# A change to a kernel

A Trainium2 kernel in Tile. Each change is traced through the code before it is run; then its result is given, and at the end why.

## The inputs

From the reference program:

~~~python
D_MODEL = 1024
BATCH = 1
SEQ = 512
DEPTH = 1
CHUNK = 64
A_HEADS = D_MODEL // 128
A_HEAD_DIM = 64
A_LEFT_CHUNKS = 8
A_BAND = A_LEFT_CHUNKS + 1
A_MAX_REL = 128
B_HEADS = D_MODEL // 128
B_Q_LORA = D_MODEL // 4
B_KV_LORA = D_MODEL // 8
B_NOPE = 64
B_ROPE = 32
B_V_DIM = 64
B_QK_DIM = B_NOPE + B_ROPE
ROPE_THETA = 10000.0
Q_BLOCK = 128
A_WIDTH = A_HEADS * A_HEAD_DIM
B_WIDTH = B_HEADS * B_V_DIM
D_MIX = A_WIDTH + B_WIDTH
IN_COLS = 3 * A_WIDTH + B_Q_LORA + B_KV_LORA + B_ROPE
D_FF = ((8 * D_MODEL // 3 + 127) // 128) * 128
EPS = 1e-6
NEG_INF = -1e30
CONV_WIDTH = D_MODEL // 2
RWKV_WIDTH = D_MODEL - CONV_WIDTH
RWKV_HEAD = 64
RWKV_HEADS = RWKV_WIDTH // RWKV_HEAD
CONV_K = 31
DECAY_LORA = 64
A_LORA = 64
GATE_LORA = 160
D_FF_2 = 2816
FFN_CONV_K = 3
N_RWKV_IN = 3 * RWKV_WIDTH + DECAY_LORA + A_LORA + GATE_LORA
N_IN = 2 * CONV_WIDTH + N_RWKV_IN
RMS_EPS = 1e-6
LN_EPS = 1e-5
LNX_EPS = 64e-5
_drawn_inputs = setup_inputs
def setup_inputs(seed=0):
    out = dict(first_inputs(seed))
    for name, value in second_inputs(seed + 1).items():
        if name != "x":
            out[name + "_2"] = value
    return out
def setup_inputs(seed=0):
    import zlib
    import numpy as np
    out = dict(_drawn_inputs(seed))
    spreads = {}
    factors = {'mix_norm': 4.59,
     'a_q_norm': 8.0,
     'a_k_norm': 8.0,
     'b_q_lat_norm': 8.0,
     'b_kv_lat_norm': 7.97,
     'b_q_nope_norm': 8.0,
     'b_q_rope_norm': 8.0,
     'b_k_nope_norm': 8.0,
     'b_k_rope_norm': 8.0,
     'ffn2_norm': 2.696,
     'mix_pre_g_2': 2.737,
     'mix_post_g_2': 3.769,
     'conv_dw_b_2': 7.093,
     'conv_ln_g_2': 15.96,
     'conv_ln_b_2': 37.096,
     'w2_2': 5.873,
     'k_k_2': 39.82,
     'k_a_2': 3.992,
     'lnx_g_2': 18.68,
     'lnx_b_2': 50.85,
     'ffn_pre_g_2': 2.869,
     'ffn_post_g_2': 4.144,
     'ffn_dw_b_2': 7.506}
    for name, (base, spread) in spreads.items():
        noise = np.random.default_rng([zlib.crc32(name.encode()), seed]).standard_normal(out[name].shape)
        drawn = base * np.exp(spread * noise) if base else spread * noise
        out[name] = __import__('jax').numpy.asarray(drawn.astype(out[name].dtype))
    for name, factor in factors.items():
        out[name] = (out[name] * factor).astype(out[name].dtype)
    return out
~~~

## The kernel

This version passes the check below. Parts that the changes do not touch are left out, as marked.

~~~python
import math
from contextlib import ExitStack, contextmanager
import numpy as np
import concourse.bacc as bacc
import concourse.bass as bass
import concourse.tile as tile
from concourse import mybir
from concourse.bass_utils import run_bass_kernel_spmd
F32 = mybir.dt.float32
F32R = mybir.dt.float32r
U32 = mybir.dt.uint32
AF = mybir.ActivationFunctionType
ALU = mybir.AluOpType
AX = mybir.AxisListType
PSUM = bass.MemoryType.PSUM
P = 128
T = 512
D = 1024
KD = D // P
FF = 2816
MF = FF // P
NH = 8
BIG = 1.0e30
def _cols(v, n=None):
    v = np.asarray(v).reshape(-1)
    k = -(-v.size // P)
    if v.size != k * P:
        v = np.concatenate([v, np.zeros(k * P - v.size, v.dtype)])
    return v.reshape(k, P).T
def _wtiles(w):
    k, m = w.shape
    return np.ascontiguousarray(w.reshape(k // P, P, m // P, P).transpose(2, 1, 0, 3))
# ... lines 33 to 93 left out
    tri = [(same & (i2[:, None] <= i2[None, :])).astype(f), (same & (i2[:, None] < i2[None, :])).astype(f)]
# ... lines 95 to 115 left out
LATE = ("mean256", "mean128", "blkB", "rot", "cos", "sin", "hide", "tri", "masks", "below")
# ... lines 117 to 157 left out
def _spans(parts):
    at, o = {}, 0
    for n, v in parts:
        at[n] = (o, o + v.shape[1])
        o += v.shape[1]
    return at
def pipe(n, *stages):
    out = []
    for t in range(n + len(stages) - 1):
        for s in reversed(range(len(stages))):
            if 0 <= t - s < n:
                cost, f = stages[s]
                out.append((cost, lambda f=f, u=t - s: f(u)))
    return out
def weave(*streams):
    total = [sum(c for c, _ in s) or 1.0 for s in streams]
    done, at = [0.0] * len(streams), [0] * len(streams)
    while True:
        left = [i for i, s in enumerate(streams) if at[i] < len(s)]
        if not left:
            return
        i = min(left, key=lambda i: (done[i] + 0.5 * streams[i][at[i]][0]) / total[i])
        cost, f = streams[i][at[i]]
        at[i] += 1
        done[i] += cost
        f()
class Net:
    def __init__(self, ctx, tc, A, out, vec_at, cst_at, dbg=None):
# ... lines 186 to 189 left out
        pool = lambda n, b=1, **k: ctx.enter_context(tc.tile_pool(name=n, bufs=b, **k))
        self.pc = pool("const")
# ... lines 192 to 194 left out
        self.ps = pool("ps", 8, space=PSUM)
# ... lines 196 to 201 left out
        for k in range(KD):
            t = self.px.tile([P, T], F32, tag=f"x{k}", name=f"x{k}")
            (nc.sync if k % 2 == 0 else nc.scalar).dma_start(t, A["x"][k * P : (k + 1) * P, :])
            self.x.append(t)
        self.vec = self.pc.tile([P, nv], F32, tag="vec", name="vec")
        nc.gpsimd.dma_start(self.vec, A["vec"])
        self.cst = self.pc.tile([P, ncst], F32, tag="cst", name="cst")
        nc.gpsimd.dma_start(self.cst, A["cst"][:, :ncst])
        self.eps = {}
        for e in (0.0, 1e-12, 1e-6, 1e-5, 64e-5):
            t = self.pc.tile([P, 1], F32, tag=f"eps{e}", name="eps")
            nc.vector.memset(t, e)
            self.eps[e] = t
    def v(self, name, j=None, n=1):
        a, b = self.vec_at[name]
        return self.vec[:, a:b] if j is None else self.vec[:, a + j : a + j + n]
    def c(self, name):
        a, b = self.cst_at[name]
        return self.cst[:, a:b]
    def bank(self, dt=F32):
        self.n += 1
        return self.ps.tile([P, T], dt, tag="ps", name=f"ps{self.n}")
    @contextmanager
    def phase(self, name, third=True):
        with self.tc.tile_pool(name=name, bufs=1) as p:
            self.pt = p
            self.slots = self.slots[:2] + ([(p, 2)] if third else [])
            yield p
    def late(self, pool, name, tag):
        a, b = self.cst_at[name]
        t = pool.tile([P, b - a], F32, tag=tag, name=name)
        self.nc.gpsimd.dma_start(t, self.A["cst"][:, a:b])
        return t
    def acc(self):
        self.n += 1
        return self.px.tile([P, T], F32, tag="acc", name=f"acc{self.n}", bufs=3)
    def tmp(self, tag, bufs=2, shape=(P, T), dt=F32):
        self.n += 1
        return self.pt.tile(list(shape), dt, tag=tag, name=f"{tag}{self.n}", bufs=bufs)
    def mm(self, *a, **k):
        self.nc.tensor.matmul(*a, **k)
    def weights(self, src, n, keep=None):
        nc = self.nc
        self.n += 1
        if keep is not None:
            pool, tags = keep
            raw, hi, lo = (
                pool.tile([P, n], dt, tag=t, name=f"{t}_w{self.n}") for t, dt in zip(tags, (F32, F32R, F32R))
# ... lines 250 to 253 left out
        raw, hi, lo = (
            pool.tile([P, D], dt, tag=f"{t}{k}", name=f"{t}_{self.n}") for t, dt in (("raw", F32), ("whi", F32R), ("wlo", F32R))
        )
        return self.split_weights(raw, hi, lo, src, n)
    def split_weights(self, raw, hi, lo, src, n):
        nc = self.nc
        nc.sync.dma_start(raw[:, :n], src)
        nc.scalar.copy(hi[:, :n], raw[:, :n])
        nc.vector.tensor_sub(lo[:, :n], raw[:, :n], hi[:, :n].bitcast(F32))
        return hi, lo
    def halves(self, hi, lo, src):
        self.nc.scalar.copy(hi, src)
        self.nc.vector.tensor_sub(lo, src, hi.bitcast(F32))
    def mm3(self, ps, w, x, start, stop):
        (wh, wl), (xh, xl) = w, x
        self.mm(ps, wh, xh, start=start, stop=False)
        self.mm(ps, wh, xl, start=False, stop=False)
        self.mm(ps, wl, xh, start=False, stop=stop)
    def dense(self, ps, src, x, m=P):
        for _, f in self.dense_steps(lambda: ps, src, x, m=m):
            f()
    def dense_steps(self, bank, src, x, after=None, m=P, split=8):
# ... lines 276 to 291 left out
    def group(self, src, n, x, afters):
        ps = [self.bank() for _ in range(n)]
        nk = len(x)
        for k in range(nk):
            wh, wl = self.weights(src[k], n * P)
            for m in range(n):
                s = slice(m * P, m * P + P)
                self.mm3(ps[m], (wh[:, s], wl[:, s]), x[k], k == 0, k == nk - 1)
        for p, after in zip(ps, afters):
            after(p)
    def add_square(self, acc, x, first, gain=1.0):
        nc = self.nc
        if first:
            nc.scalar.activation(acc, x, AF.Square, scale=gain)
        else:
            self.n += 1
            s = self.px.tile([P, T], F32, tag="sq", name=f"sq{self.n}", bufs=1)
            nc.scalar.activation(s, x, AF.Square, scale=gain)
            nc.vector.tensor_add(acc, acc, s)
    def rstd(self, acc, mat, r, eps=1e-6, rows=P):
        nc = self.nc
        ps = self.bank()
        self.mm(ps[:rows], mat[:rows, :rows], acc[:rows], start=True, stop=True)
        self.nrsqrt(r[:rows], ps[:rows], acc[:rows], eps)
    def nrsqrt(self, r, v, t, eps):
        nc = self.nc
        e = self.eps[eps][: r.shape[0]]
        nc.scalar.activation(r, v, AF.Ln, bias=e)
        nc.scalar.activation(r, r, AF.Exp, scale=-0.5)
        nc.scalar.activation(t, r, AF.Square, scale=math.sqrt(0.5))
        nc.vector.scalar_tensor_tensor(t, v, e, t, op0=ALU.add, op1=ALU.mult)
        nc.vector.scalar_tensor_tensor(r, t, -1.5, r, op0=ALU.add, op1=ALU.mult)
    def log_exp(self):
        self.tc.keep_in_program_order(self.nc.scalar.preload_act_table_set("natural_log_exp_and_others"))
    def gained(self, gain):
        nc = self.nc
        out = []
        for k in range(KD):
            hi = self.px.tile([P, T], F32R, tag=f"xh{k}", name=f"xh{k}_{self.n}")
            lo = self.px.tile([P, T], F32R, tag=f"xl{k}", name=f"xl{k}_{self.n}")
            self.n += 1
            g = gain(k)
            nc.scalar.activation(hi, self.x[k], AF.Copy, scale=g)
            nc.vector.scalar_tensor_tensor(lo, self.x[k], g, hi.bitcast(F32), op0=ALU.mult, op1=ALU.subtract)
            out.append((hi, lo))
        return out
    def stats(self):
        acc = self.acc()
        for k in range(KD):
            self.add_square(acc, self.x[k], k == 0)
        return acc
    def swiglu(self, acc, gname, gu, down, new2=None, side=()):
# ... lines 344 to 346 left out
        with self.phase("h", False) as ph:
# ... lines 348 to 351 left out
            for m in range(MF):
# ... lines 353 to 361 left out
                hi = ph.tile([P, T], F32R, tag=f"hh{m}", name=f"hh{m}_{self.n}")
                lo = ph.tile([P, T], F32R, tag=f"hl{m}", name=f"hl{m}_{self.n}")
# ... lines 364 to 378 left out
    def attention(self, acc):
        nc, A = self.nc, self.A
        new = self.acc()
        with self.phase("att", False) as pa:
            tile_ = lambda shape, tag, dt=F32, bufs=1: pa.tile(list(shape), dt, tag=tag, name=f"{tag}_{self._n()}", bufs=bufs)
# ... lines 384 to 387 left out
            def token_stats():
                ps = self.bank()
                for i in range(4):
                    self.mm(ps[:, i : i + 1], acc[:, i * P : (i + 1) * P], self.c("mean")[:, 0:1], start=True, stop=True)
                nc.vector.tensor_copy(rt[:, 4:8], ps[:, :4])
                self.nrsqrt(rt[:, 0:4], rt[:, 4:8], rt[:, 8:12], 1e-6)
                nc.vector.tensor_scalar_mul(rt[:, 0:4], rt[:, 0:4], -1.0)
                self.rstd(acc, self.c("mean"), r)
# ... lines 396 to 401 left out
            R = slice(64, 96)
            def norm_head(src, sq, gain, out, mat, rows):
                rr = self.tmp("rr")
                self.rstd(sq, mat, rr, rows=rows)
                nc.vector.scalar_tensor_tensor(out, src[:rows], gain[:rows], rr[:rows], op0=ALU.mult, op1=ALU.mult)
            def squared(src, rows=P):
                sq = self.tmp("sqa", 4)
                nc.scalar.activation(sq[:rows], src[:rows], AF.Square)
                return sq
            def rotate(x, out):
                ps = self.bank()
                self.mm(ps[:96], rot[:96, :96], x[:96], start=True, stop=True)
                t = self.tmp("hn", 1)
                nc.vector.tensor_mul(t[R], ps[R], sin[R])
                nc.vector.tensor_mul(out, x[R], cos[R])
                nc.vector.tensor_add(out, out, t[R])
            lat, sqs = {}, {}
            def lat_done(j):
                def f(ps):
                    lat[j] = tile_([P, T], f"kb{4 + j}")
                    nc.vector.tensor_mul(lat[j], ps, r)
                    if j == 1:
                        self.add_square(sqs[0], lat[1], False)
                    else:
                        sqs[j] = squared(lat[j])
                return f
            def latent(js, mat, gname, tags):
                rr = self.tmp("rr")
                self.rstd(sqs[js[0]], mat, rr)
                o = []
                for j, t in enumerate(js):
                    t = lat[t]
                    nc.vector.scalar_tensor_tensor(t, t, self.v(gname, j), rr, op0=ALU.mult, op1=ALU.mult)
                    hi, lo = (tile_([P, T], tags[2 * j + n], F32R) for n in range(2))
                    self.halves(hi, lo, t)
                    o.append((hi, lo))
                return o
# ... lines 439 to 459 left out
            def b_key(h):
                ps = self.bank()
                s = slice(h % 4 * P, (h % 4 + 1) * P)
                self.mm3(ps, [w[:, s] for w in st["wk", h // 4]], st["ck"][0], True, True)
                kb[h] = ps, squared(ps, 64)
            def b_key_norm(h):
                ps, sq = kb[h]
                kb[h] = t = tile_([P, T], f"kb{h}")
                norm_head(ps, sq, gq[:, 2:3], t[:64], blkB, 64)
                nc.scalar.copy(t[R], kr[R])
            def b_query(h):
                if h % 4 == 0:
                    st["wq"] = self.weights(A["w_uq"][h // 4], 768, (pa, ("wr", "wqh", "wql")))
                ps = self.bank()
                for k in range(2):
                    s = slice(k * 384 + h % 4 * 96, k * 384 + h % 4 * 96 + 96)
                    self.mm3(ps[:96], [w[:, s] for w in st["wq"]], st["cq"][k], k == 0, k == 1)
                qb[h] = ps, squared(ps, 96)
            def b_query_norm(h):
                ps, sq = qb[h]
                qb[h] = t = tile_([P, T], f"qb{h}")
                norm_head(ps, sq, gq[:, 1:2], t[:96], blkB, 96)
# ... lines 482 to 496 left out
            def a_done(j):
                def f(ps):
                    qka[j] = tile_([P, T], f"qa{j}")
                    nc.vector.tensor_mul(qka[j], ps, r)
                    sqs["a", j] = squared(qka[j])
                return f
            def a_norm(j):
                t = qka[j]
                norm_head(t, sqs["a", j], gq[:, 0:1] if j < 4 else self.v("ak"), t, self.c("blkm"), P)
# ... lines 506 to 509 left out
            def key_rot():
                rotate(st["kp"], kr[R])
            def key_rope():
                st["kp"] = lat[3]
                norm_head(lat[3], sqs[3], self.v("bk"), lat[3][:96], blkB, 96)
            def set_ck():
                st["ck"] = latent([2], mean128, "kvlat", ["pt4", "pt5"])
            def set_cq():
                st["cq"] = latent([0, 1], mean256, "qlat", ["pt0", "pt1", "pt2", "pt3"])
            l3, l2, l0, l1 = (lats(j) for j in (3, 2, 0, 1))
            weave(
                l3[:1] + one(1.0, token_stats) + l3[1:] + l2 + one(0.9, key_rope) + l0 + one(0.9, set_ck)
                + one(0.9, key_rot) + l1
            )
            weave(
                [(2.6, lambda k=k: a_values(k)) for k in range(8)] + a_proj,
                one(2.6, b_values) + one(0.9, set_cq)
                + pipe(NH, (0.65, b_key), (0.86, b_key_norm))
                + pipe(NH, (1.3, b_query), (0.86, b_query_norm), (0.86, lambda h: rotate(qb[h], qb[h][R]))),
            )
            a_norm(7)
            os_ = []
            for j in range(8):
                hi = self.px.tile([P, T], F32R, tag=f"xh{j}", name=f"oh{j}")
                lo = self.px.tile([P, T], F32R, tag=f"xl{j}", name=f"ol{j}")
# ... lines 535 to 537 left out
            def scores(u):
# ... lines 539 to 549 left out
                for i in range(4):
# ... lines 551 to 557 left out
                    )
                    nc.scalar.activation(e[:, :n], e[:, :n], AF.Exp, bias=mx[:, 0:1], scale=-1.0, accum_out=mx[:, 1:2])
                    nc.vector.reciprocal(mx[:, 2:3], mx[:, 1:2])
                    nc.vector.tensor_scalar_mul(e[:, :n], e[:, :n], mx[:, 2:3])
            def transposes(u):
                pts[u] = [tile_([P, T], f"pt{4 * (u % 2) + j}") for j in range(4)]
                e = dict(es)
                for j in range(4):
                    ps = self.bank()
                    for i in range(j, 4):
                        nc.tensor.transpose(ps[:, i * P : (i + 1) * P], e[i][:, j * P : (j + 1) * P], self.c("ident"))
                    nc.scalar.copy(pts[u][j][:, j * P :], ps[:, j * P :])
            def values(u):
                h = u % NH
                f, rows = h // 2, slice((h % 2) * 64, (h % 2) * 64 + 64)
                v = (vb if u < NH else va)[:, :, f * P : (f + 1) * P]
                po = self.bank()
                for j in range(4):
                    self.mm(po[:, j * P :], v[:, j, :], pts[u][j][:, j * P :], start=j == 0, stop=j == 3)
                hi, lo = os_[4 + f if u < NH else f]
                self.halves(hi[rows], lo[rows], po[rows])
            weave(pipe(2 * NH, (2.1, scores), (1.1, transposes), (2.1, values)))
            for m in range(KD):
                ps = self.bank()
                self.dense(ps, A["w_out"][m], os_[4:] + os_[:4])
                nc.vector.tensor_add(self.x[m], self.x[m], ps)
                self.add_square(new, self.x[m], m == 0)
        return new
    def modulation(self):
        nc, A = self.nc, self.A
        pm = self.px
        sc = self.pc.tile([P, KD], F32, tag="silu_c", name="silu_c")
        self.mod = self.pc.tile([P, 48], F32, tag="mod", name="mod")
        st = {}
        def start():
            nc.scalar.activation(sc, self.v("c"), AF.Silu)
        def rows(g, k):
            raw = self.pt.tile([P, D], F32, tag="ada", name=f"ada{g}_{k}", bufs=2)
            nc.gpsimd.dma_start(raw, A["ada_w"][g, k])
            if k == 0:
                st[g] = self.pt.tile([P, D], F32, tag="adas", name=f"adas{g}")
                nc.vector.tensor_scalar_mul(st[g], raw, sc[:, 0:1])
            else:
                nc.vector.scalar_tensor_tensor(st[g], raw, sc[:, k : k + 1], st[g], op0=ALU.mult, op1=ALU.add)
        def total(g):
            ps = self.bank()
            for j in range(8):
                self.mm(ps[:, j : j + 1], st[g][:, j * P : (j + 1) * P], self.c("ones")[:, 0:1], start=True, stop=True)
            o = slice(g * 8, g * 8 + 8)
            nc.vector.tensor_add(self.mod[:, o], ps[:, :8], self.v("ada_b")[:, o])
# ... lines 608 to 611 left out
    def columns(self, n):
        self.n += 1
        return self.pc.tile([P, n], F32, tag=f"col{self.n}", name=f"col{self.n}")
    def mixer(self, acc1, acc2, stop):
# ... lines 616 to 627 left out
        nc.vector.scalar_tensor_tensor(ngt, self.mod[:, 16:24], -1.0, self.v("mpost"), op0=ALU.mult, op1=ALU.mult)
        dp = self.pd
        dB = dp.tile([P, 32, 64], F32, tag="dB", name="dB")
        dT = dp.tile([4, 32, 32, 32], F32, tag="dT", name="dT")
        dX = dp.tile([4, 32, 32, 32], F32, tag="dX", name="dX")
        dY = dp.tile([KD, P, T], F32, tag="dY", name="dY")
        C = math.exp(-0.5)
        item = lambda c, f, *a: [(c, lambda: f(*a))]
        HR = lambda h: slice((h % 2) * 64, (h % 2) * 64 + 64)
        xt_ = lambda k: self.px.tile([P, T], F32, tag=f"x{k}", name=f"x{k}_{self._n()}")
        with self.tc.tile_pool(name="mix", bufs=1) as pb:
            keep = lambda shape, tag, dt=F32: pb.tile(list(shape), dt, tag=tag, name=f"{tag}_{self._n()}")
            ra = [keep([P, 2, T], f"ra{f}") for f in range(4)]
            kb = [keep([P, 2, T], f"kb{f}") for f in range(4)]
            bv = [keep([P, T], f"bv{f}") for f in range(4)]
            us = [keep([P, T + 30], f"u{j}") for j in range(4)]
            gd = [keep([P, T], f"gd{j}") for j in range(2)]
            pc = keep([P, 4, 8], "pc")
            vt = keep([P, 4, T], "vt")
            syy = keep([P, T], "syy")
            cv, solved = {}, []
            def conv(j, t):
                w, src = self.v("dww", j * 31 + t), us[j][:, t : t + T]
                if t == 0:
                    cv[j] = xt_(4 + j)
                    with self.tc.issue_after(solved[0]):
                        nc.vector.tensor_scalar(cv[j], src, w, self.v("dwb", j), op0=ALU.mult, op1=ALU.add)
                else:
                    nc.vector.scalar_tensor_tensor(cv[j], src, w, cv[j], op0=ALU.mult, op1=ALU.add)
            taps = lambda j: [(0.65, lambda t=t: conv(j, t)) for t in range(31)]
            with self.phase("mixa", False) as pa:
                tile_ = lambda shape, tag, dt=F32, bufs=1: pa.tile(list(shape), dt, tag=tag, name=f"{tag}_{self._n()}", bufs=bufs)
                tri = self.late(pa, "tri", "tri")
                below = self.late(pa, "below", "below")
                self.log_exp()
# ... lines 663 to 675 left out
                self.nrsqrt(rr, ps, t1, 1e-12)
                xs = self.modulated(fgs, rr, 0, lambda: tile_([P, T], "rf", bufs=2))
                def residual():
                    r1, t = tile_([P, T], "m"), tile_([P, T], "rn")
                    self.rstd(acc1, self.c("mean"), r1)
                    ps = self.bank()
                    self.mm(ps, self.c("mean"), acc2, start=True, stop=True)
                    nc.scalar.activation(t, r1, AF.Square)
                    nc.vector.tensor_mul(syy, t, ps)
                    for k in range(KD):
                        y = self.x[k]
                        nc.vector.scalar_tensor_tensor(y, y, nfg[:, k : k + 1], r1, op0=ALU.mult, op1=ALU.mult)
                        nc.gpsimd.dma_start(dY[k], y)
                def shifted(j, out):
                    def f(ps):
                        mu = self.v("mu", j)
                        nc.scalar.activation(out, ps, AF.Copy, scale=mu1[:, j : j + 1])
                        nc.vector.scalar_tensor_tensor(
                            out[:, 1:], ps[:, : T - 1], mu, out[:, 1:], op0=ALU.mult, op1=ALU.add
                        )
                    return f
                def dense(j, after):
                    return self.dense_steps(self.bank, A["w_in2"][j - 6], xs, after, split=4)
                st = {}
                kf, af = [None] * 4, [None] * 4
                stok = [tile_([P, T], f"s{i}") for i in range(4)]
                def rates(i):
                    if i == 0:
                        nc.scalar.activation(wt[:64], wa[:64], AF.Tanh)
                    ps = self.bank()
                    self.mm(ps, wt[:65, i * P : (i + 1) * P], w2[:65], start=True, stop=True)
                    nc.scalar.activation(stok[i], ps, AF.Sigmoid)
                def gates(f):
                    ps = self.bank()
                    self.mm(ps, a2[64:, f * P : (f + 1) * P], wa[64:], start=True, stop=True)
                    af[f] = xt_(4 + f)
                    nc.scalar.activation(af[f], ps, AF.Sigmoid, bias=self.v("a0", f))
                def keynorm(f):
                    sq = tile_([P, T], "sq", bufs=2)
                    nc.scalar.activation(sq, kf[f], AF.Square, scale=self.v("kk", f))
                    ps = self.bank()
                    self.mm(ps, self.c("blk"), sq, start=True, stop=True)
                    m = tile_([P, T], "m")
                    nc.vector.tensor_scalar_max(m, ps, 1e-24)
                    rn = tile_([P, T], "rn")
                    self.nrsqrt(rn, m, sq, 0.0)
                    kk = tile_([P, T], "kk", bufs=2)
                    nc.vector.scalar_tensor_tensor(kk, kf[f], nkk[:, f : f + 1], rn, op0=ALU.mult, op1=ALU.mult)
                    st["kk", f] = kk
                def decay(f, g):
                    fs = slice(f * P, (f + 1) * P)
                    if g == 0:
                        st["dec", f] = [tile_([P, T], n, bufs=2) for n in ("dp", "dm", "di")]
                    ex = st["dec", f]
                    ps = self.bank()
                    for i in range(2):
                        self.mm(ps[:, i * 256 : i * 256 + 256], stok[2 * g + i][:, fs], tri, start=True, stop=True)
                    v = ps.rearrange("p (i n t) -> p i n t", i=2, n=2)
                    for e, n, sgn in ((0, 0, -C), (1, 1, -C), (2, 0, C)):
                        o = ex[e][:, g * 256 : g * 256 + 256].rearrange("p (i t) -> p i t", i=2)
                        nc.scalar.activation(o, v[:, :, n, :], AF.Exp, scale=sgn)
                    if g == 1:
                        nc.scalar.copy(pc[:, f, :], ex[0].rearrange("p (c t) -> p c t", c=8)[:, :, 63])
                def products(f):
                    dp_, dm, di = st["dec", f]
                    kk, a, k = st["kk", f], af[f], kf[f]
                    nc.vector.tensor_mul(ra[f][:, 1, :], kk, dm)
                    nc.vector.scalar_tensor_tensor(kk, a, -1.0, kk, op0=ALU.mult, op1=ALU.mult)
                    nc.vector.tensor_mul(kb[f][:, 1, :], kk, di)
                    nc.vector.tensor_scalar(a, a, self.v("ka", f), ka1[:, f : f + 1], op0=ALU.mult, op1=ALU.add)
                    nc.vector.tensor_mul(k, k, a)
                    nc.vector.tensor_mul(kb[f][:, 0, :], k, di)
                def lower(f):
                    b = tile_([P, 8, 64], "B", bufs=2)
                    for hh in range(2):
                        R = slice(hh * 64, hh * 64 + 64)
                        ps = self.bank()
                        for c in range(8):
                            ct, q = slice(c * 64, c * 64 + 64), c % 2 * 64
                            o = ps[q : q + 64, c // 2 * 64 : c // 2 * 64 + 64]
                            self.mm(o, ra[f][R, 1, ct], kb[f][R, 1, ct], start=True, stop=True)
                        bc = below.unsqueeze(1).broadcast_to([P, 4, 64])
                        pv = ps[:, :256].rearrange("p (i s) -> p i s", i=4)
                        nc.vector.tensor_mul(b[:, hh * 4 : hh * 4 + 4, :], pv, bc)
                    nc.sync.dma_start(dB[:, f * 8 : f * 8 + 8, :], b)
                def reads(f):
                    rf = st["r", f]
                    s = tile_([P, T], "sq", bufs=2)
                    nc.vector.scalar_tensor_tensor(s, rf, self.v("rk", f), kf[f], op0=ALU.mult, op1=ALU.mult)
                    ps = self.bank()
                    self.mm(ps, self.c("blk"), s, start=True, stop=True)
                    nc.vector.tensor_mul(ra[f][:, 0, :], rf, st["dec", f][0])
                    nc.scalar.copy(bv[f], ps)
                def solve_start():
                    st["Bs"] = b = tile_([P, 32, 32], "Bs")
                    for g in range(4):
                        G, c = slice(g * 32, g * 32 + 32), g % 2 * 32
                        nc.sync.dma_start(b[G], dB[G, :, c : c + 32].rearrange("r u c -> u r c"))
                    st["Ts"] = t = tile_([P, 32, 32], "Ts")
                    nc.gpsimd.memset(t, 0.0)
                    nc.gpsimd.memset(t.rearrange("p r c -> p (r c)")[:, ::33], 1.0)
                def solve_step(i):
                    b, t = st["Bs"], st["Ts"]
                    n, c = 31 - i, i + 1
                    tm = tile_([P, 256], "Tm")
                    o = tm[:, : n * c].rearrange("p (r c) -> p r c", r=n)
                    nc.vector.tensor_mul(
                        o, b[:, i + 1 :, i : i + 1].broadcast_to([P, n, c]), t[:, i : i + 1, :c].broadcast_to([P, n, c])
                    )
                    ins = nc.vector.tensor_add(t[:, i + 1 :, :c], t[:, i + 1 :, :c], o)
                    if i == 30:
                        solved.append(ins.ins)
                def solve_end():
                    t = st["Ts"]
                    x = tile_([P, 32, 32], "Bs")
                    nc.scalar.copy(x, t.rearrange("p r c -> p c r"))
                    nc.sync.dma_start(dT.rearrange("b u r c -> (b u) r c"), t)
                    nc.sync.dma_start(dX.rearrange("b u r c -> (b u) r c"), x)
                def k_done(f):
                    def g(ps):
                        kf[f] = xt_(f)
                        shifted(1 + f, kf[f])(ps)
                    return g
                def r_done(f):
                    def g(ps):
                        st["r", f] = tile_([P, T], f"r{f}")
                        shifted(5 + f, st["r", f])(ps)
                    return g
                def v_done(f):
                    def g(ps):
                        st["v", f] = tile_([P, T], "rf", bufs=2)
                        shifted(9 + f, st["v", f])(ps)
                    return g
                def v_turn(f):
                    v = st["v", f]
                    ps = self.bank()
                    for i in range(4):
                        nc.tensor.transpose(ps[:, i * P : (i + 1) * P], v[:, i * P : (i + 1) * P], self.c("ident"))
                    nc.scalar.copy(vt[:, :, f * P : (f + 1) * P], ps.rearrange("p (i c) -> p i c", i=4))
                    nc.vector.tensor_mul(bv[f], bv[f], v)
                def u_done(j):
                    def g(ps):
                        nc.scalar.copy(us[j][:, 30:], ps)
                    return g
                def ug_done(j):
                    def g(ps):
                        s = tile_([P, T], "sq", bufs=2)
                        nc.scalar.activation(s, ps, AF.Sigmoid)
                        nc.vector.tensor_mul(us[j][:, 30:], us[j][:, 30:], s)
                    return g
                def gd_done(j):
                    def g(ps):
                        shifted(13 + j, gd[j])(ps)
                        nc.scalar.activation(gd[j], gd[j], AF.Sigmoid)
                    return g
                self.group(A["w_in2k"], 6, xs, [shifted(0, wa)] + [k_done(f) for f in range(4)] + [r_done(0)])
                chain = lambda f: (
                    item(0.9, keynorm, f) + item(0.9, decay, f, 0) + item(0.9, decay, f, 1) + item(0.1, products, f)
                    + item(1.8, lower, f) + item(0.9, reads, f)
                )
                uv = lambda j: dense(15 + j, u_done(j)) + dense(19 + j, ug_done(j))
                rv = lambda f: dense(9 + f, v_done(f))
                weave(
                    dense(6, r_done(1)) + dense(7, r_done(2)) + dense(8, r_done(3)) + uv(0),
                    item(0.1, residual) + sum([item(0.9, rates, i) + item(0.9, gates, i) for i in range(4)], []) + chain(0),
                )
                weave(uv(1) + uv(2), chain(1) + chain(2) + chain(3))
                weave(
                    uv(3) + sum([rv(f) + item(0.5, v_turn, f) for f in range(4)], [])
                    + dense(13, gd_done(0)) + dense(14, gd_done(1)),
                    item(0.4, solve_start) + sum([item(0.4, solve_step, i) for i in range(31)], []) + item(1, solve_end),
                )
            conv_rest = taps(0) + taps(1) + taps(2) + taps(3)
            return self.scan(ra, kb, bv, vt, gd, pc, syy, cv, conv_rest, (ncg, nlg, ngt), (dB, dT, dX, dY), stop)
    def modulated(self, g, r, at, scratch):
        nc = self.nc
        out = []
        for k in range(KD):
            hi = self.px.tile([P, T], F32R, tag=f"xh{k}", name=f"xh{k}_{self._n()}")
            lo = self.px.tile([P, T], F32R, tag=f"xl{k}", name=f"xl{k}_{self._n()}")
            t, sh = scratch(), self.mod[:, at + k : at + k + 1]
            nc.vector.scalar_tensor_tensor(t, self.x[k], g[:, k : k + 1], r, op0=ALU.mult, op1=ALU.mult)
            nc.scalar.activation(hi, t, AF.Identity, bias=sh)
            nc.vector.scalar_tensor_tensor(lo, t, sh, hi.bitcast(F32), op0=ALU.add, op1=ALU.subtract)
            out.append((hi, lo))
        return out
    def scan(self, ra, kb, bv, vt, gd, pc, syy, cv, conv_rest, gains, scratch, stop):
        nc, A = self.nc, self.A
        ncg, nlg, ngt = gains
        dB, dT, dX, dY = scratch
        item = lambda c, f, *a: [(c, lambda: f(*a))]
        HR = lambda h: slice((h % 2) * 64, (h % 2) * 64 + 64)
        CR = lambda c: slice((c % 2) * 64, (c % 2) * 64 + 64)
        HS = lambda h: slice(h * 64, h * 64 + 64)
        with self.phase("mixb", False) as pa:
            tile_ = lambda shape, tag, dt=F32, bufs=1: pa.tile(list(shape), dt, tag=tag, name=f"{tag}_{self._n()}", bufs=bufs)
            xt_ = lambda k: self.px.tile([P, T], F32, tag=f"x{k}", name=f"x{k}_{self._n()}")
# ... lines 873 to 881 left out
            for q in range(2):
                R = slice(q * 64, q * 64 + 64)
                nc.vector.tensor_copy(pcm[R, :, :, q], pc[R].rearrange("p f c -> p c f"))
            os_ = []
            for j in range(8):
                hi = self.px.tile([P, T], F32R, tag=f"xh{j}", name=f"oh{j}_{self._n()}")
                lo = self.px.tile([P, T], F32R, tag=f"xl{j}", name=f"ol{j}_{self._n()}")
                os_.append((hi, lo))
            st = {}
            def conv_mean():
                ps = self.bank()
                for j in range(4):
                    self.mm(ps, self.c("mean512"), cv[j], start=j == 0, stop=j == 3)
                for j in range(4):
                    nc.vector.tensor_sub(cv[j], cv[j], ps)
            def conv_rstd():
                ps = self.bank()
                sq = None
                for j in range(4):
                    sq = tile_([P, T], "ys", bufs=2)
                    nc.scalar.activation(sq, cv[j], AF.Square)
                    self.mm(ps, self.c("mean512"), sq, start=j == 0, stop=j == 3)
                st["cr"] = tile_([P, T], "yr", bufs=2)
                self.nrsqrt(st["cr"], ps, sq, 1e-5)
            def conv_out(j):
                t = cv[j]
                nc.vector.scalar_tensor_tensor(t, t, ncg[:, j : j + 1], st["cr"], op0=ALU.mult, op1=ALU.mult)
                nc.scalar.activation(t, t, AF.Silu, bias=self.v("clb", j))
                self.halves(*os_[j], t)
            def load(i):
                u = lambda d: d.rearrange("t (h i) s -> t h i s", i=4)[:, :, i, :]
                for q in range(2):
                    r = slice(64 * q + 32, 64 * q + 64)
                    nc.sync.dma_start(bo[r, :, :32], u(dB)[r, :, :32])
                for t, d in ((tt, dT), (xt, dX)):
                    for g in range(4):
                        c = g % 2 * 32
                        src = d[g].rearrange("(h i) r c -> r h i c", i=4)[:, :, i, :]
                        nc.sync.dma_start(t[g * 32 : g * 32 + 32, :, c : c + 32], src)
            def turn(i, n, tag):
                ps = self.bank()
                for f in range(4):
                    nc.tensor.transpose(ps[:, f * P : (f + 1) * P], kb[f][:, n, i * P : (i + 1) * P], self.c("ident"))
                st[tag, i] = t = tile_([P, T], tag, bufs=2)
                nc.scalar.copy(t, ps)
            def scores(i, n):
                ps = self.bank()
                sc = tile_([P, 2, 192], f"sc{n}", bufs=2)
                for m in range(2):
                    h = n % 2 + 4 * (n // 2) + 2 * m
                    f, R = h // 2, HR(h)
                    for c in (2 * i, 2 * i + 1):
                        ct, o = slice(c * 64, c * 64 + 64), ps[CR(c), m * 192 : m * 192 + 192]
                        self.mm(o[:, :128].rearrange("p (n t) -> p n t", n=2), kb[f][R, 0, ct], ra[f][R, :, ct], start=True, stop=True)
                        self.mm(o[:, 128:], kb[f][R, 1, ct], ra[f][R, 0, ct], start=True, stop=True)
                    st["sc", i, h] = sc[:, m]
                nc.vector.tensor_mul(sc.rearrange("p m t -> p (m t)"), ps[:, :384], masks)
            def inverse1(i):
                ps = self.bank()
                for h in range(NH):
                    for R in (slice(0, 64), slice(64, 128)):
                        self.mm(ps[R, HS(h)], bo[R, h, :], xt[R, h, :], start=True, stop=True)
                st["z", i] = z = tile_([P, T], "z")
                nc.scalar.copy(z, ps)
            def inverse2(i):
                ps = self.bank()
                for h in range(NH):
                    for R in (slice(0, 64), slice(64, 128)):
                        self.mm(ps[R, HS(h)], tt[R, h, :], st["z", i][R, HS(h)], start=True, stop=True)
                st["x64", i] = x = tile_([P, T], "x64", bufs=2)
                nc.vector.tensor_add(x, xt.rearrange("p h t -> p (h t)"), ps)
            def step1(c):
# ... lines 954 to 960 left out
                if c:
                    for f in range(4):
                        a = ra[f][:, 1, c * 64 : c * 64 + 64]
                        self.mm(ps[R, f * P : (f + 1) * P], a, st["S", c][:, f], start=False, stop=f == 3, skip_group_check=True)
                nc.scalar.copy(st["z1", i][R], ps[R])
            def step2(c):
                i, R = c // 2, CR(c)
                ps = self.bank()
                for h in range(NH):
                    self.mm(ps[R, HS(h)], st["x64", i][R, HS(h)], st["z1", i][R, HS(h)], start=True, stop=True)
                nc.scalar.copy(st["un", i][R], ps[R])
            def step3(c):
                i, R = c // 2, CR(c)
# ... lines 974 to 976 left out
                for n, x in (("kt", vt[R, i]), ("bt", st["un", i][R])):
                    for f in range(4):
                        fs = slice(f * P, (f + 1) * P)
                        self.mm(ps[:, fs], st[n, i][R, fs], x[:, fs], start=n == "kt" and f == 0, stop=n == "bt" and f == 3, skip_group_check=True)
                S = tile_([P, 4, P], "S", bufs=4)
                pv = ps.rearrange("p (f i) -> p f i", f=4)
# ... lines 983 to 990 left out
            def read(c):
# ... lines 992 to 994 left out
                for h in range(NH):
# ... lines 996 to 998 left out
                    if c:
                        self.mm(o, st["S", c][:, f, HR(h)], ra[f][:, 0, ct], start=False, stop=False)
                    self.mm(o, st["un", i][R, HS(h)], sc[R, 128:], start=False, stop=True)
                if c % 2 == 0:
                    st["y", i] = tile_([P, 4, P], "y", bufs=2)
                nc.scalar.copy(st["y", i][:, :, R], ps[:, :256].rearrange("p (f t) -> p f t", f=4))
            def norm1(i):
                y = st["y", i].rearrange("p f t -> p (f t)")
                ps = self.bank()
                self.mm(ps, self.c("blkm"), y, start=True, stop=True)
                nc.vector.tensor_sub(y, y, ps)
                st["sq", i] = sq = tile_([P, T], "ys", bufs=2)
                nc.scalar.activation(sq, y, AF.Square)
            def norm2(i):
                y4, sq = st["y", i], st["sq", i]
                rr = tile_([P, T], "yr", bufs=2)
                self.rstd(sq, self.c("blkm"), rr, 64e-5)
                y = y4.rearrange("p f t -> p (f t)")
                nc.vector.tensor_mul(y, y, rr)
            def norm3(i):
                y4, ti = st["y", i], slice(i * P, (i + 1) * P)
                pg = self.bank()
                for f in range(4):
                    fs = slice(f * P, (f + 1) * P)
                    self.mm(pg[:, fs], g2[:, fs], gd[0][:, ti], start=True, stop=False)
                    self.mm(pg[:, fs], g2b[:, fs], gd[1][:32, ti], start=False, stop=True)
                for f in range(4):
                    fs, y = slice(f * P, (f + 1) * P), y4[:, f, :]
                    nc.vector.scalar_tensor_tensor(y, y, nlg[:, f : f + 1], bv[f][:, ti], op0=ALU.mult, op1=ALU.add)
                    nc.vector.scalar_tensor_tensor(y, y, self.v("lnxb", f), pg[:, fs], op0=ALU.add, op1=ALU.mult)
                    self.halves(os_[4 + f][0][:, ti], os_[4 + f][1][:, ti], y)
            self.log_exp()
            prep = lambda i: (
                item(0.1, load, i) + item(0.5, turn, i, 0, "kt") + item(0.5, turn, i, 1, "bt")
                + sum([item(1.3, scores, i, n) for n in range(4)], []) + item(1.7, inverse1, i) + item(1.7, inverse2, i)
            )
            seq = lambda i: sum([item(1.7, step1, c) + item(0.9, step2, c) + item(1.7, step3, c) for c in (2 * i, 2 * i + 1)], [])
            post = lambda i: (
                item(2.6, read, 2 * i) + item(2.6, read, 2 * i + 1) + item(0.9, norm1, i) + item(0.9, norm2, i) + item(1.8, norm3, i)
            )
            n = len(conv_rest)
            cut = lambda a: conv_rest[n * a // 5 : n * (a + 1) // 5]
            weave(prep(0), cut(0))
            for i in range(4):
                weave(seq(i), prep(i + 1) if i < 3 else item(3.4, conv_mean) + item(3.4, conv_rstd), post(i - 1) if i else [], cut(i + 1) if i < 3 else [])
                if i == 2:
                    weave(cut(4))
            weave(post(3), sum([item(1, conv_out, j) for j in range(4)], []))
            if stop == "mix":
                for j in range(8):
# ... lines 1049 to 1054 left out
            def out_done(m):
                def g(ps):
                    t = xt_(m)
                    first = m == 0
                    self.add_square(sums[0], ps, first)
                    nc.scalar.activation(t, ps, AF.Copy, scale=ngt[:, m : m + 1])
                    self.add_square(sums[2], t, first)
                    if first:
                        nc.vector.tensor_mul(sums[1], t, ys[m])
                    else:
                        p = tile_([P, T], "ys", bufs=2)
                        nc.vector.tensor_mul(p, t, ys[m])
                        nc.vector.tensor_add(sums[1], sums[1], p)
                    ms.append(t)
# ... lines 1069 to 1073 left out
            for m in range(KD):
                weave(self.dense_steps(self.bank, A["w_out2"][m], os_, out_done(m)))
            r, r4, t = (tile_([P, T], n, bufs=2) for n in ("yr", "yr", "y"))
            self.rstd(sums[0], self.c("mean"), r)
# ... lines 1078 to 1091 left out
    def conv_ffn(self):
# ... lines 1093 to 1097 left out
        with self.phase("h2", False) as ph:
            tile_ = lambda shape, tag, dt=F32, bufs=1: ph.tile(list(shape), dt, tag=tag, name=f"{tag}_{self._n()}", bufs=bufs)
            xs = self.modulated(gs, self.r4, 24, lambda: tile_([P, T], "zg", bufs=3))
            hs, zs = {}, {}
            def taps(j):
                def g(ps):
                    m = j // 2 + MF * (j % 2)
                    w = lambda n: self.v("fdw", m * 3 + n)
                    z = tile_([P, T], "zg" if j % 2 == 0 else "zv", bufs=3 if j % 2 == 0 else 2)
                    nc.scalar.activation(z, ps, AF.Identity, bias=self.v("fdb", m), scale=w(2))
                    for n in (1, 2):
                        nc.vector.scalar_tensor_tensor(z[:, n:], ps[:, : T - n], w(2 - n), z[:, n:], op0=ALU.mult, op1=ALU.add)
                    zs[j] = z
                    if j % 2 == 0:
                        nc.scalar.activation(z, z, AF.Silu)
                        return
                    nc.vector.tensor_mul(z, z, zs[j - 1])
                    hi = tile_([P, T], f"hh{j // 2}", F32R)
                    lo = tile_([P, T], f"hl{j // 2}", F32R)
                    self.halves(hi, lo, z)
                    hs[j // 2] = (hi, lo)
                return g
# ... lines 1120 to 1124 left out
            def down_done(m):
                def g(ps):
                    self.add_square(acc, ps, m == 0)
                    t = self.px.tile([P, T], F32, tag=f"xh{m}", name=f"f{m}_{self._n()}")
                    nc.scalar.activation(t, ps, AF.Copy, scale=ngt[:, m : m + 1])
                    fs.append(t)
                return g
# ... lines 1132 to 1140 left out
    def _n(self):
        self.n += 1
        return self.n
    def dump(self):
        for k in range(KD):
            (self.nc.sync if k % 2 == 0 else self.nc.scalar).dma_start(self.out[k * P : (k + 1) * P, :], self.x[k])
    def run(self, stop=None):
        A = self.A
# ... lines 1149 to 1164 left out
def build(nc, shapes, inputs_like, stop=None):
    A = {n: nc.dram_tensor("in_" + n, s, F32, kind="ExternalInput").ap() for n, s in shapes.items()}
    out = nc.dram_tensor("out_0", (D, T), F32, kind="ExternalOutput").ap()
    with tile.TileContext(nc) as tc, ExitStack() as ctx:
        Net(ctx, tc, A, out, _spans(_vectors(inputs_like)), _spans(_constants())).run(stop)
def kernel(**inputs):
    inputs = {n: np.asarray(v) for n, v in inputs.items()}
    arrays = _arrays(inputs)
    nc = bacc.Bacc("TRN2", target_bir_lowering=False, num_devices=1)
    build(nc, {n: a.shape for n, a in arrays.items()}, inputs)
    r = run_bass_kernel_spmd(nc, [{"in_" + n: a for n, a in arrays.items()}], core_ids=[0])
    return np.ascontiguousarray(r.results[0]["out_0"].T)[None]
~~~

## The check

Each version is built for the chip and then run in the instruction-level simulator with its race detector on. The run must end, and the outputs must be finite and agree with the reference within bounds. A version can fail by a data race, a semaphore race, a deadlock, NaN or inf, wrong values, a read of memory that it has not written, or a refusal by the build. The simulator fills memory that was never written with NaN and refuses most reads of bytes that still belong to an earlier tile. Tile gives a tile its slot at its first write; tiles of one tag take their slots in the order in which the code first writes them, while other ready work may be reordered; a deadlock over slots is found when the kernel is built. The race detector takes semaphore waits and drains, with what follows from them, as order. Queue order serves between TensorE's matmuls and transposes, except in the row-tile case below; on another engine it does not order a compute instruction's write after an earlier compute instruction's read, whatever the distance. It also counts as data races, when nothing orders them, two engines on one PSUM bank and 32-partition quadrant, reads included; two matmuls from different row tiles of one tiling mode into one bank and quadrant; and two Pool instructions in which different Q7 cores both read or both write the same 16 partitions, the cores being counted from each operand's start partition. A wait on an engine's compute instruction covers its earlier compute instructions. Most reads of SBUF or PSUM bytes last written under another tensor's name are refused, padding included.

## Change 1, to the kernel above

~~~diff
--- before.py
+++ after.py
@@ -722,20 +722,18 @@
                     kk = tile_([P, T], "kk", bufs=2)
                     nc.vector.scalar_tensor_tensor(kk, kf[f], nkk[:, f : f + 1], rn, op0=ALU.mult, op1=ALU.mult)
                     st["kk", f] = kk
-                def decay(f, g):
+                def decay(f):
                     fs = slice(f * P, (f + 1) * P)
-                    if g == 0:
-                        st["dec", f] = [tile_([P, T], n, bufs=2) for n in ("dp", "dm", "di")]
-                    ex = st["dec", f]
-                    ps = self.bank()
-                    for i in range(2):
-                        self.mm(ps[:, i * 256 : i * 256 + 256], stok[2 * g + i][:, fs], tri, start=True, stop=True)
-                    v = ps.rearrange("p (i n t) -> p i n t", i=2, n=2)
-                    for e, n, sgn in ((0, 0, -C), (1, 1, -C), (2, 0, C)):
-                        o = ex[e][:, g * 256 : g * 256 + 256].rearrange("p (i t) -> p i t", i=2)
-                        nc.scalar.activation(o, v[:, :, n, :], AF.Exp, scale=sgn)
-                    if g == 1:
-                        nc.scalar.copy(pc[:, f, :], ex[0].rearrange("p (c t) -> p c t", c=8)[:, :, 63])
+                    st["dec", f] = ex = [tile_([P, T], n, bufs=2) for n in ("dp", "dm", "di")]
+                    for g in range(2):
+                        ps = self.bank()
+                        for i in range(2):
+                            self.mm(ps[:, i * 256 : i * 256 + 256], stok[2 * g + i][:, fs], tri, start=True, stop=True)
+                        v = ps.rearrange("p (i n t) -> p i n t", i=2, n=2)
+                        for e, n, sgn in ((0, 0, -C), (1, 1, -C), (2, 0, C)):
+                            o = ex[e][:, g * 256 : g * 256 + 256].rearrange("p (i t) -> p i t", i=2)
+                            nc.scalar.activation(o, v[:, :, n, :], AF.Exp, scale=sgn)
+                    nc.scalar.copy(pc[:, f, :], ex[0].rearrange("p (c t) -> p c t", c=8)[:, :, 63])
                 def products(f):
                     dp_, dm, di = st["dec", f]
                     kk, a, k = st["kk", f], af[f], kf[f]
@@ -745,6 +743,7 @@
                     nc.vector.tensor_scalar(a, a, self.v("ka", f), ka1[:, f : f + 1], op0=ALU.mult, op1=ALU.add)
                     nc.vector.tensor_mul(k, k, a)
                     nc.vector.tensor_mul(kb[f][:, 0, :], k, di)
+                    nc.vector.tensor_mul(ra[f][:, 0, :], st["r", f], dp_)
                 def lower(f):
                     b = tile_([P, 8, 64], "B", bufs=2)
                     for hh in range(2):
@@ -764,8 +763,7 @@
                     nc.vector.scalar_tensor_tensor(s, rf, self.v("rk", f), kf[f], op0=ALU.mult, op1=ALU.mult)
                     ps = self.bank()
                     self.mm(ps, self.c("blk"), s, start=True, stop=True)
-                    nc.vector.tensor_mul(ra[f][:, 0, :], rf, st["dec", f][0])
-                    nc.scalar.copy(bv[f], ps)
+                    nc.vector.tensor_mul(bv[f], ps, st["v", f])
                 def solve_start():
                     st["Bs"] = b = tile_([P, 32, 32], "Bs")
                     for g in range(4):
@@ -812,7 +810,6 @@
                     for i in range(4):
                         nc.tensor.transpose(ps[:, i * P : (i + 1) * P], v[:, i * P : (i + 1) * P], self.c("ident"))
                     nc.scalar.copy(vt[:, :, f * P : (f + 1) * P], ps.rearrange("p (i c) -> p i c", i=4))
-                    nc.vector.tensor_mul(bv[f], bv[f], v)
                 def u_done(j):
                     def g(ps):
                         nc.scalar.copy(us[j][:, 30:], ps)
@@ -829,20 +826,18 @@
                         nc.scalar.activation(gd[j], gd[j], AF.Sigmoid)
                     return g
                 self.group(A["w_in2k"], 6, xs, [shifted(0, wa)] + [k_done(f) for f in range(4)] + [r_done(0)])
-                chain = lambda f: (
-                    item(0.9, keynorm, f) + item(0.9, decay, f, 0) + item(0.9, decay, f, 1) + item(0.1, products, f)
-                    + item(1.8, lower, f) + item(0.9, reads, f)
+                chain = pipe(
+                    4, (0.9, keynorm), (1.8, decay), (0.1, products), (1.8, lower), (0.9, reads)
                 )
                 uv = lambda j: dense(15 + j, u_done(j)) + dense(19 + j, ug_done(j))
                 rv = lambda f: dense(9 + f, v_done(f))
                 weave(
-                    dense(6, r_done(1)) + dense(7, r_done(2)) + dense(8, r_done(3)) + uv(0),
-                    item(0.1, residual) + sum([item(0.9, rates, i) + item(0.9, gates, i) for i in range(4)], []) + chain(0),
+                    dense(6, r_done(1)) + dense(7, r_done(2)) + dense(8, r_done(3))
+                    + sum([rv(f) + item(0.5, v_turn, f) for f in range(4)], []),
+                    item(0.1, residual) + sum([item(0.9, rates, i) + item(0.9, gates, i) for i in range(4)], []) + chain,
                 )
-                weave(uv(1) + uv(2), chain(1) + chain(2) + chain(3))
                 weave(
-                    uv(3) + sum([rv(f) + item(0.5, v_turn, f) for f in range(4)], [])
-                    + dense(13, gd_done(0)) + dense(14, gd_done(1)),
+                    uv(0) + uv(1) + uv(2) + uv(3) + dense(13, gd_done(0)) + dense(14, gd_done(1)),
                     item(0.4, solve_start) + sum([item(0.4, solve_step, i) for i in range(31)], []) + item(1, solve_end),
                 )
             conv_rest = taps(0) + taps(1) + taps(2) + taps(3)
~~~

### Trace

1. Hunks in order.
   - `decay(f, g)` becomes `decay(f)`. It allocates dp/dm/di (bufs=2), takes two "ps" banks in a loop, and writes `pc[:, f, :]` at the end.
   - `products` gains `tensor_mul(ra[f][:, 0, :], st["r", f], dp_)`.
   - `reads` loses that product and the scalar copy into `bv[f]`. It now writes `bv[f]` from `ps` times `st["v", f]` (tag "rf", bufs=2).
   - `v_turn` loses its in-place product on `bv[f]`.
   - The per-f chains become one five-stage `pipe`.
   - The four `rv`/`v_turn` pairs move into the first weave, all `uv` go to the last one, and the middle weave goes.

2. `decay`. For f=0, g=0: one bank, columns 0-255 from `stok[0]` and 256-511 from `stok[1]`. The three Exps write columns 0-255 of the dp, dm and di tiles. For g=1: `stok[2]`, `stok[3]`, columns 256-511. `pc` then takes column 63 of each of the 8 chunks of ex[0], now fully written. The matmuls, widths and `start=True, stop=True` flags are the old ones. All four `rates` stand before `chain` in the stream, so the `stok` tiles are written. The values are unchanged.

3. Order of the pipe. `reversed(range(len(stages)))` gives, at tick t: reads(t-4), lower(t-3), products(t-2), decay(t-1), keynorm(t).
   - Tick 0: k0. Tick 1: d0, k1. Tick 2: p0, d1, k2. Tick 3: l0, p1, d2, k3.
   - Tick 4: r0, l1, p2, d3. Tick 5: r1, l2, p3. Tick 6: r2, l3. Tick 7: r3.

4. Does a two-slot tag overrun?
   - kk: kk2 is first written in keynorm(2) at tick 2, after products(0), the last user of kk0. kk3 comes after products(1). Closed.
   - dp/dm/di: decay(2) at tick 3 reuses the slots of decay(0). Had `reads(0)` at tick 4 still read `st["dec", 0][0]`, the last read of that tile would stand in the code after decay(2)'s first write. The changed `reads` has no such line, and products(0) at tick 2 is the last user. decay(3) at tick 4 follows products(1) at tick 3. Closed.
   - sq, m, rn: in the two streams every use begins and ends inside one item (`keynorm`, `reads`, `ug_done`, `residual`). No item holds such a tile across another. "B" likewise ends at its DMA to `dB`.

5. `products` reads `st["r", f]`, and the dictionary entry must exist when the Python runs. Entry 0 comes from `group`. Entries 1-3 come from dense(6), (7), (8) in the other stream, so the weave positions matter. The lines of `dense_steps` are left out. The printed `(0.65, b_key)` for three matmuls and 1.3 for six suggest about 5.2 for a dense of 24. Under that estimate stream one totals 7*5.2 + 2.0 = 38.4. Stream two totals 0.1 + 7.2 + 4*5.5 = 29.3.
   - products(0), (1), (2), (3) have fractions (done + half cost)/total of 0.37, 0.53, 0.72, 0.88.
   - r_done(1), (2), (3) end by about 0.14, 0.27, 0.41. The entries exist, and Tile sees the write before the read. This closes with margin.

6. `reads` needs `st["v", f]`, a narrower margin. In stream two, reads(0..3) sit at 18.75, 23.35, 26.15, 28.85 over 29.3 = 0.640, 0.797, 0.892, 0.985. In stream one the dense outputs complete at 20.8, 26.5, 32.2, 37.9. With a last step of about 1.3 cost, the selection fractions are 0.525, 0.673, 0.822, 0.970. Each v_done(f) precedes reads(f), the tightest being f=3 at 0.970 against 0.985. With steps of 2.6 they come earlier still. A separate zero-cost final step would land at 0.987 and miss, but whether one exists is in unprinted lines and is not assumed.

7. "rf" has two slots and now has two readers per tile, `v_turn` and `reads`. Could v_done(2) come before reads(0)? That would block the slot of v0; v_turn(2)'s bank, first written in code order, would stand before the bank of reads(0), and the two would wait for each other. By the same numbers reads(0) is at 0.640 and v_done(2) at about 0.80 to 0.82. reads(1) is at 0.797, v_done(3) at 0.95 to 0.97. v_turn(0) and v_turn(1) (0.548, 0.697) are also before those. So every earlier user of the slot is issued before the new first write. The scratch tiles of `modulated` ended before `group`. No cycle.

8. `residual` and the x tags. `k_done` allocates `xt_(f)` while `self.x[f]` still awaits `residual`. `group` holds 6 banks, `residual` needs 2, total 8. `residual` comes before other banks: its fraction is 0.05/29.3 = 0.002 against about 0.017 for the first dense step of 1.3. It is still the first item, so this dependence is as tight as before and no tighter. `af[f] = xt_(4 + f)` follows `residual` in the stream.

9. `bv`. New value: block sum (`blk` matmul) times v. Old value: copy of that sum, later times v. Both are fp32 products of the same operands. `nc.vector.tensor_mul(bv[f], ps, st["v", f])` has one PSUM input and one SBUF input, all from partition 0. The Trainium skill's PSUM page bars only a second PSUM tensor input to VectorE. `kf[f]` in `reads` is already scaled by `tensor_mul(k, k, a)` in products(f), two ticks earlier, as in the old chain.

10. `ra[f][:, 0, :]`: written in products(f) from r and dp. `lower` reads only `ra[f][R, 1, ct]` and `kb[f][R, 1, ct]`, so nothing reads half 0 until `scan`. The three inputs are 128-partition SBUF tiles of [P, 512]. The DVE add to the neighbouring `kb` write touches other bytes.

11. `v_turn` now only transposes v and copies into `vt`. Transposes read v while `reads` on VectorE reads it too: two reads of SBUF, no hazard. Each bank of `v_turn` and `reads` has one producer engine and one consumer, ordered by the tile.

12. Last weave. `solve_start` reads `dB`; all four `lower` items ended in the first weave, so the DRAM writes precede in code and Tile orders them. `uv(0..3)` fill `us[j][:, 30:]` before `conv_rest` runs in `scan`; `ug_done` follows `u_done` for each j. `conv` takes `xt_(4 + j)`, whose earlier holder `af[j]` ended in products(j). `solved[0]` is set by step 30 before. Tags, shapes and bufs are unchanged, so space does not grow.

13. Weighing. No certain fault was found. The riskiest new access is `st["v", f]` in `reads`, both for existence and for the two "rf" slots. It is closed by the weave key `(done[i] + 0.5 * streams[i][at[i]][0]) / total[i]`, which puts v_done(3) before reads(3) narrowly and reads(0) before v_done(2) comfortably. The remaining doubt is the step costs in the unprinted `dense_steps`. The forecast is a pass.

Verdict before the run: it passes the check (chance of passing: 82 in 100).

### Result

The version passed the check.

## Why change 1 passed

A near version read memory that it had not written, or went out of bounds:

~~~text
RuntimeError: Attempt to read data for sbuf tensor bv0_950_7458 (id: 1151) accessed memory that's potentially conflicting with
  - hl3_782_5227 (line 363, 
~~~

From that version to this one:

~~~diff
--- before.py
+++ after.py
@@ -764,5 +764,5 @@
                     ps = self.bank()
                     self.mm(ps, self.c("blk"), s, start=True, stop=True)
-                    nc.scalar.copy(bv[f], ps)
+                    nc.vector.tensor_mul(bv[f], ps, st["v", f])
                 def solve_start():
                     st["Bs"] = b = tile_([P, 32, 32], "Bs")
@@ -811,5 +811,4 @@
                         nc.tensor.transpose(ps[:, i * P : (i + 1) * P], v[:, i * P : (i + 1) * P], self.c("ident"))
                     nc.scalar.copy(vt[:, :, f * P : (f + 1) * P], ps.rearrange("p (i c) -> p i c", i=4))
-                    nc.vector.tensor_mul(bv[f], bv[f], v)
                 def u_done(j):
                     def g(ps):
~~~

The riskiest point is the move of `rv(f)` and `v_turn(f)` into the first weave, beside `chain`. On the costs estimated from the passing code, `v_turn(0)` is issued at about 0.548 of its stream and `reads(0)` at about 0.640.

The near version still had `nc.vector.tensor_mul(bv[f], bv[f], v)` in `v_turn`, while the first write of `bv[f]`, `nc.scalar.copy(bv[f], ps)`, stood in `reads`. By the positions above, the in-place product for f=0 therefore came first. Its message names a read of `bv0_950_7458` over bytes of `hl3_782_5227`, a tile from an earlier phase. In the starting kernel every `chain` had finished in an earlier weave than `v_turn`, which protected the same product.

Here `nc.vector.tensor_mul(bv[f], ps, st["v", f])` is the first and only write of `bv[f]`, and it does not read it. It needs that `v_done(f)` has run. With a last step of about 1.3 cost, the closest pair is about 0.970 for `v_done(3)` against 0.985 for `reads(3)`.

The deciding rule comes from the check and the message: most reads of bytes last written under another tensor's name are refused. Tile tracks accesses in code order, so it cannot supply a write that comes later. The new product takes one PSUM input, which the PSUM page allows.

On a chip. No chip run of this version is shown, and a pass in the simulator leaves that open.

The trace in hindsight. The forecast was right. Steps 6 and 7 decided it: `v_done(f)` before `reads(f)`, and `reads(0)` before `v_done(2)`. Recomputed, the totals 38.4 and 29.3 and the fractions hold. Step 10 is false in "The three inputs are 128-partition SBUF tiles": the product has two inputs, `st["r", f]` and `dp_`, and one output. Its last sentence speaks of a "DVE add"; the new line is a `tensor_mul` into `ra[f][:, 0, :]`, and it is still true that it touches other bytes than the `kb` write. Step 11 noted that `v_turn` now only transposes, but no step said that the old in-place product would have read `bv[0]` before its first write. Steps 5 to 8 rested on guessed costs for the left-out `dense_steps`. The result settles that `st["v", 3]` existed in time and that no slot deadlock arose; it does not confirm the exact fractions.

To carry over. When two item streams are woven differently, check for each buffer written in one stream and updated in place in the other which item now comes first. Fold the update into the first write only if its other operand is already there by then.
